# A change to a kernel

A Trainium2 kernel in raw Bass. Each change is traced through the code before it is run; then its result is given, and at the end why.

## The inputs

From the reference program:

~~~python
D_MODEL = 1024
BATCH = 1
SEQ = 1024
DEPTH = 1
DEC_BATCH = 8
DEC_SEQ = 8
PAST_LEN = 1024
PAGE_SIZE = 128
D_CONV = D_MODEL // 2
CONV_WIDTH = 3
N_HEADS = 8
HEAD_DIM = 64
D_ATT = N_HEADS * HEAD_DIM
D_FF = 4 * D_MODEL
Q_BLOCK = 128
RMS_EPS = 1e-6
SB_BIAS_INIT = -8.0
SPLIT_POINTS = (D_CONV, 2 * D_CONV, 3 * D_CONV,
                3 * D_CONV + D_ATT, 3 * D_CONV + 2 * D_ATT, 3 * D_CONV + 3 * D_ATT,
                3 * D_CONV + 3 * D_ATT + D_MODEL)
D_IN = 3 * D_CONV + 3 * D_ATT + 2 * D_MODEL
kernel_name = "hybrid_shortconv_stickbreaking_step"
_drawn_inputs = setup_inputs
def setup_inputs(seed: int = 0) -> dict:
    key = jax.random.key(seed)
    ks = jax.random.split(key, 20)
    n_pages = PAST_LEN // PAGE_SIZE
    n_used = DEC_BATCH * n_pages
    n_pool = n_used + n_used // 4
    f32 = jnp.float32
    x_prompt = jax.random.normal(ks[0], (BATCH, SEQ, D_MODEL), f32)
    x_sample = jax.random.normal(ks[1], (DEC_BATCH, DEC_SEQ, D_MODEL), f32)
    cache_k = jax.random.normal(ks[2], (DEPTH, n_pool, PAGE_SIZE, N_HEADS, HEAD_DIM), f32)
    cache_v = jax.random.normal(ks[3], (DEPTH, n_pool, PAGE_SIZE, N_HEADS, HEAD_DIM), f32)
    state_conv = jax.random.normal(ks[4], (DEPTH, DEC_BATCH, CONV_WIDTH - 1, D_CONV), f32)
    page_table = jax.random.permutation(ks[5], n_pool)[:n_used].astype(jnp.int32).reshape(DEC_BATCH, n_pages)
    norm1_w = 1.0 + 0.02 * jax.random.normal(ks[6], (DEPTH, D_MODEL), f32)
    w_in = jax.random.normal(ks[7], (DEPTH, D_MODEL, D_IN), f32) * D_MODEL ** -0.5
    conv_w = jax.random.normal(ks[8], (DEPTH, CONV_WIDTH, D_CONV), f32) * CONV_WIDTH ** -0.5
    w_proj_conv = jax.random.normal(ks[9], (DEPTH, D_CONV, D_MODEL), f32) * D_CONV ** -0.5
    w_proj_attn = jax.random.normal(ks[10], (DEPTH, D_ATT, D_MODEL), f32) * D_ATT ** -0.5
    att_bias = SB_BIAS_INIT + 0.1 * jax.random.normal(ks[16], (DEPTH, N_HEADS), f32)
    w_out = jax.random.normal(ks[11], (DEPTH, D_MODEL, D_MODEL), f32) * D_MODEL ** -0.5
    norm2_w = 1.0 + 0.02 * jax.random.normal(ks[12], (DEPTH, D_MODEL), f32)
    w_up = jax.random.normal(ks[13], (DEPTH, D_MODEL, D_FF), f32) * D_MODEL ** -0.5
    w_down = jax.random.normal(ks[14], (DEPTH, D_FF, D_MODEL), f32) * D_FF ** -0.5
    norm_f_w = 1.0 + 0.02 * jax.random.normal(ks[15], (D_MODEL,), f32)
    return {"x_prompt": x_prompt, "x_sample": x_sample, "cache_k": cache_k, "cache_v": cache_v,
            "state_conv": state_conv, "page_table": page_table, "norm1_w": norm1_w, "w_in": w_in,
            "conv_w": conv_w, "w_proj_conv": w_proj_conv, "w_proj_attn": w_proj_attn,
            "att_bias": att_bias, "w_out": w_out,
            "norm2_w": norm2_w, "w_up": w_up, "w_down": w_down, "norm_f_w": norm_f_w}
def setup_inputs(seed=0):
    import zlib
    import numpy as np
    out = dict(_drawn_inputs(seed))
    spreads = {}
    factors = {'cache_k': 5.94,
     'cache_v': 4.694,
     'w_proj_attn': 4.687,
     'att_bias': 8.0,
     'norm2_w': 3.39,
     'norm_f_w': 2.846}
    for name, (base, spread) in spreads.items():
        noise = np.random.default_rng([zlib.crc32(name.encode()), seed]).standard_normal(out[name].shape)
        drawn = base * np.exp(spread * noise) if base else spread * noise
        out[name] = __import__('jax').numpy.asarray(drawn.astype(out[name].dtype))
    for name, factor in factors.items():
        out[name] = (out[name] * factor).astype(out[name].dtype)
    return out
~~~

## The kernel

This version passes the check below. Parts that the changes do not touch are left out, as marked.

~~~python
from contextlib import ExitStack
import collections
import itertools
import concourse.bass as bass
from concourse import mybir
F32 = mybir.dt.float32
F32R = mybir.dt.float32r
I32 = mybir.dt.int32
ALU = mybir.AluOpType
ACT = mybir.ActivationFunctionType
P = 128
EPS = 1e-6
Z_MAX = 40.0
MASKED = -1e30
Q, K, V, C, U, B = range(6)
# ... lines 16 to 22 stand in the diff
def hybrid_layer(nc, x_prompt, x_sample, cache_k, cache_v, state_conv, page_table, norm1_w, w_in, conv_w,
                 w_proj_conv, w_proj_attn, att_bias, w_out, norm2_w, w_up, w_down, norm_f_w,
                 y_prompt, y_sample, k_prompt, v_prompt, conv_prompt, k_sample, v_sample, conv_sample):
    _, SEQ, D = x_prompt.shape
    NSEQ, NEW, _ = x_sample.shape
    _, N_POOL, PAGE, NH, HD = cache_k.shape
    N_PAGES = page_table.shape[1]
    DC = state_conv.shape[3]
    D_FF = w_up.shape[2]
    SMP = NSEQ * NEW
    NTOK = SEQ + SMP
    KT = D // P
    NB = SEQ // P
    NPAIR = NH * HD // P
    PAST = N_PAGES * PAGE
# ... lines 38 to 43 stand in the diff
    COL_GC, COL_GA = 3 * DC + 3 * NH * HD, 3 * DC + 3 * NH * HD + D
    xp = x_prompt.rearrange("o (a p) n -> p (o a) n", p=P)
# ... lines 46 to 48 left out
    ck = cache_k.rearrange("o n p h d -> (o n) p (h d)")
    cv = cache_v.rearrange("o n p h d -> (o n) p (h d)")
# ... lines 51 to 59 left out
    with ctx:
        cursor = [(nc.sbuf_base + 31) // 32 * 32]
        def place(name, shape, dt, at=None):
            size = 4
            for n in shape[1:]:
                size *= n
            off = cursor[0] if at is None else at
            if at is None:
                cursor[0] += (size + 31) // 32 * 32
# ... lines 69 to 78 stand in the diff
        AT_W2 = AT_CW + 3 * NPAIR
        N_COL = AT_W2 + KT
# ... lines 81 to 83 left out
        pages = place("pages", [1, NSEQ * N_PAGES], I32)
# ... lines 85 to 89 left out
        WIDE = KT * NTOK
# ... lines 91 to 100 left out
        br = place("br", [P, WIDE], F32)
# ... lines 102 to 133 left out
        qs = place("qs", [P, NPAIR * SMP], F32)
        ks = place("ks", [P, NPAIR * SMP], F32)
        vs = place("vs", [SMP, NPAIR * P], F32)
# ... lines 137 to 144 left out
        tl = [place(f"tl{s}", [P, GRAN * 2 * P], F32R) for s in range(NT)]
        stage = [place(f"stage{s}", [P, GRAN * P], F32) for s in range(2)]
        otmp = place("otmp", [P, 2 * P], F32)
        ends = place("ends", [P, NPAIR * N_END], F32)
        zc = [place(f"zc{s}", [P, SEQ], F32) for s in range(NZ)]
        assert cursor[0] <= r4
        kx.append(place("kx1", [P, NTOK], F32R))
        qz = [place(f"qz{h}", [P, SEQ], F32R) for h in range(2)]
# ... lines 153 to 160 stand in the diff
        swT = place("swT", [P, (N_PAGES + 1) * P], F32)
        end_rows = place("end_rows", [NPAIR * N_END, P], F32)
# ... lines 163 to 170 left out
        def blocks(t, n=P):
            return t.rearrange("p (k n) -> p k n", n=n)
        ps = ctx.enter_context(nc.psum_tensor("ps", [P, 8 * 512], F32))
# ... lines 174 to 180 left out
        def bank(b, a=0, e=512):
            return ps[:, b * 512 + a:b * 512 + e]
        ZB, TURN, AVB = 3, 5, 7
        SUM = (2, 7)
        credits = []
        def sem(name, credit=0):
            s = ctx.enter_context(nc.semaphore(name))
            if credit:
                credits.append((s, credit))
            return s
        consts_in = sem("consts_in")
        const_step = sem("const_step")
        w1_in, bias_in = sem("w1_in"), sem("bias_in")
# ... lines 194 to 219 left out
        conv_out, conv_in, qz_zero = sem("conv_out"), sem("conv_in"), sem("qz_zero")
        ends_made, ends_turned, end_rows_made, ends_out = (sem(n) for n in ("ends_made", "ends_turned", "end_rows_made", "ends_out"))
# ... lines 222 to 228 stand in the diff
        swt_made = sem("swt_made")
        so_full, so_copied, so_made = sem("so_full"), sem("so_copied"), sem("so_made")
# ... lines 231 to 259 left out
        order = []
# ... lines 261 to 321 left out
        def head_pair(i):
# ... lines 323 to 328 left out
            def dense_halves(n):
                seen = sum(work(m) for m in range(FIRST, n + 1))
                while n >= FIRST and len(late) < 2 * N_LATE and seen * 2 * N_LATE >= (len(late) + 1) * total * AHEAD:
                    half = len(late) % 2
# ... lines 333 to 375 left out
            else:
                half = [0]
# ... lines 378 to 418 left out
        beside = collections.defaultdict(list)
# ... lines 420 to 428 left out
        for j in range(NITER):
            last = j == NITER - 1
            for g in range(GRAN):
                beside[starts[j] + (2 * g + 3 if j == 0 else 4 * g + 5)].append(("s_logits", j, g))
            at = chain[j]
            beside[at].extend([("s_new", j), ("s_cap", j)])
            beside[at + 1].append(("s_softplus", j))
            beside[at + 2].append(("s_suffix", j))
            beside[at + 4].append(("s_weights", j))
            for t in range(3):
                beside[at + 6 + t].append(("s_turn_w", j, t))
# ... lines 440 to 446 stand in the diff
                    beside[at + after].append(("load", "k", j + 2, g))
            for n, after in enumerate((13, 15) if last else (15, 22)):
                beside[at + after].append(("s_out", j, n))
        over = chain[-1] + 12
        for k, after in enumerate((0, 1, 1, 2, 2, 3, 3, 4)):
            beside[over + after].append(("b_split", k))
        beside[over + 5].append(("b_split_sample",))
        beside[over + 2].append(("gates_back", 0))
        beside[over + 3].append(("gates_back", 1))
        beside[over + 7].append(("sigmoids", 0))
        for h in range(N_BESIDE, N_GATE):
# ... lines 458 to 464 stand in the diff
        FREED = [e for e in DENSE if e[1] not in (V, C)]
        free_no = {e: n for n, e in enumerate(FREED)}
        HIGH = [e for e in DENSE if e[1] in (Q, K)]
        high_no = {e: n for n, e in enumerate(HIGH)}
# ... lines 469 to 472 left out
        TURNS = [e for e in order if e[0] in ("k_out", "v_out", "turn")]
# ... lines 474 to 483 left out
        def chunk_read(eng, i, k, c):
            if k in (V, C):
                eng.wait_ge(dense_copied, i * 6 + 3 * (k - V) + c + 1)
            else:
                eng.wait_ge(dense_free, free_no[i, k, c] + 1 + 3)
        def bank_free(eng, i, k, c):
            if i == 0 and (k, c) in AFTER:
                chunk_read(eng, 0, *AFTER[k, c])
            elif i == 0 and k in (Q, K):
                pass
            elif k == Q:
# ... lines 495 to 507 stand in the diff
                eng.wait_ge(logits_done, group - 1)
        def key_use(j):
            return 0 if j == 0 else 2 * j - 1
        def value_use(j):
            return 2 * NITER - 1 if j == NITER - 1 else 2 * j + 2
        SB = 2 + SEQ
# ... lines 514 to 624 left out
        def _(sp_):
            def weight_tile(slot, views, wait):
                sp_.wait_ge(w_split, wait)
                apart(sp_)
                dst = blocks(raw[slot])
# ... lines 630 to 633 left out
            def load_x(n):
                b, z = X_LOADS[n]
                if b < NB:
                    sp_.dma_start(blocks(xr, D)[:, b:z, :], xp[:, b:z, :]).then_inc(x_in[n], 16)
                else:
                    sp_.dma_start(xr[0:SMP, NB * D:(NB + 1) * D], xs).then_inc(x_in[n], 16)
            def store_rows(i, tile, j):
# ... lines 641 to 644 left out
                if j < 2:
                    sp_.dma_start(prompt[:, j * GRAN:(j + 1) * GRAN, ds(i * P, P)], blocks(stage[s])).then_inc(stage_out[s], 16)
                else:
                    sp_.dma_start(sample[:, ds(i * P, P)], stage[s][0:SMP, 0:P]).then_inc(stage_out[s], 16)
            def in_tile(n):
# ... lines 650 to 653 left out
                    f, k = divmod(n - 6 * NPAIR, 2)
                    weight_tile(n % 2, halves(win, 0, f * P + (COL_GC, COL_GA)[k]), n + 1)
# ... lines 656 to 666 stand in the diff
                sp_.dma_start(gates[t], gst[t % 2][:, :]).then_inc(gate_out[t % 2], 16)
            def gates_back(f):
# ... lines 669 to 686 left out
            with nc.allow_non_contiguous_dma(reason="small constants"):
                sp_.dma_start(pages[:, :], page_table.rearrange("b n -> (b n)").rearrange("(o n) -> o n", o=1)).then_inc(consts_in, 16)
                sp_.dma_start(bias_p[:, :], att_bias.to_broadcast([P, NH])).then_inc(consts_in, 16)
# ... lines 690 to 693 left out
            for e in order:
                if e[0] in ("dense", "first_half") and e[3] == 0:
                    in_tile(e[1] * 6 + e[2] + 2)
                elif e[0] == "k_out":
                    store_rows(e[1], K, e[2])
                    if e[2] == 1 and 0 < e[1] <= 2:
                        chunk_read(sp_, e[1] - 1, B, 2)
                        apart(sp_)
                        sp_.dma_start(convs[e[1] - 1], br[:, home(e[1] - 1):home(e[1] - 1) + NTOK]).then_inc(conv_out, 16)
                elif e[0] == "v_out":
                    store_rows(e[1], V, e[2])
                elif e[0] == "gate":
                    _, t, c, half = e
                    if c == 0 and half == 0:
                        in_tile(6 * NPAIR + t + 2)
                    if c == 1 and half == 0 and t > 0:
# ... lines 710 to 718 stand in the diff
                    for i in range(2):
                        sp_.dma_start(br[:, b_source(i)], convs[i]).then_inc(conv_in, 16)
                elif e[0] == "gates_back":
                    gates_back(e[1])
                elif e[0] == "load":
# ... lines 724 to 739 stand in the diff
                in_tile(base + f)
                gates_back(f)
# ... lines 742 to 749 left out
            for n, tile in enumerate(TILES):
                sp_.wait_ge(w_split, 6 * NPAIR + 3 * KT + n + (n < 2))
                apart(sp_)
                for s, view in enumerate(tail_views(tile)):
                    dst = blocks(raw[n % 3])[:, s * 4:s * 4 + 4, :] if tile[0] == "up" else raw[n % 3][:, s * 512:s * 512 + 512]
                    sp_.dma_start(dst, view).then_inc(raw_in[n % 3], 16)
# ... lines 756 to 781 left out
        def _(pool):
# ... lines 783 to 786 left out
            def step(ins):
                steps[0] += 1
                ins.then_inc(const_step, 1)
                pool.wait_ge(const_step, steps[0])
# ... lines 791 to 814 left out
                split(0, t, None)
                split_lo(t, t)
# ... lines 817 to 836 stand in the diff
                split(1, s, (dense_done, dense_no[0, s, 2] + 1))
                split_lo(s, 2 + s)
# ... lines 839 to 873 left out
        def _(pe):
            mm, tr = nc.tensor.matmul, nc.tensor.transpose
# ... lines 876 to 908 left out
            def turn_bank(e):
                n = turn_no[e]
                if n >= 2:
                    was = TURNS[n - 2]
                    if was[0] == "turn":
                        pe.wait_ge(tl_made, w_no[was] + 1)
                    else:
                        pe.wait_ge(stage_made, was[1] * 6 + 3 * (was[0] == "v_out") + was[2] + 1)
                return TURN + n % 2
            def s_turn_bank(e):
# ... lines 919 to 935 stand in the diff
                    pe.wait_ge(w_split, i * 6 + k + 1 + 2)
                    bank_free(pe, i, k, c)
                    product(bank(c, 0, width_of(c)), wh[k % 2], wl[k % 2], range(KT), xh, xl, CH[c]).then_inc(dense_done, 1)
# ... lines 939 to 952 left out
                elif e[0] == "x_end":
                    pe.wait_ge(cols_in, 16 * N_COLS_IN)
                    tr(bank(ZB, 0, N_COL), col_rows[:, :], ident[0:N_COL, 0:N_COL]).then_inc(cols_turned, 1)
                elif e[0] == "gate":
                    _, t, c, half = e
# ... lines 958 to 984 left out
                elif e[0] == "k_out":
                    tb = turn_bank(e) * 512
# ... lines 987 to 992 left out
                elif e[0] == "v_out":
                    tb = turn_bank(e) * 512
# ... lines 995 to 1015 left out
                elif e[0] == "turn":
                    _, i, u, j = e
                    a, z = groups(u)[j]
                    tb = turn_bank(e)
# ... lines 1020 to 1024 left out
                elif e[0] == "av":
# ... lines 1026 to 1034 left out
                    for b in range(a, z):
# ... lines 1036 to 1038 left out
                        mm(bank(AVB, x, 2 * P), v, th[s][:, at + x:at + 2 * P], start=(b == 0), stop=False)
                        ins = mm(bank(AVB, x, 2 * P), v, tl[s][:, at + x:at + 2 * P], start=False, stop=(b == top))
                    ins.then_inc(turned_used, 1)
                elif e[0] == "p1_end":
                    p1_over(pe)
                    pe.wait_ge(ends_made, 2 * NPAIR)
# ... lines 1045 to 1078 stand in the diff
                    if t == 0:
                        pe.wait_ge(s_w, j + 1)
                    tb = s_turn_bank(e)
                    for b in range(GRAN * t, min(GRAN * (t + 1), N_PAGES + 1)):
                        m = P if b < N_PAGES else SMP
                        ins = tr(ps[0:m, tb * 512 + (b % GRAN) * P:tb * 512 + (b % GRAN) * P + P], zs_c[:, b * P:b * P + m], ident[:, :])
# ... lines 1085 to 1112 stand in the diff
                    tb = s_turn_bank(e)
                    tr(bank(tb, 0, P), so[n][:, :], ident[:, :]).then_inc(s_turned, 1)
            base = 6 * NPAIR + 2 * KT + 2
            for f in range(KT):
                pe.wait_ge(w_split, base + f + 1)
                for c in range(3):
                    d = 3 * f + c
                    if d < 2:
                        pe.wait_ge(so_made, 2 * NITER)
# ... lines 1122 to 1220 left out
        def _(act):
# ... lines 1222 to 1238 left out
            def evac(i, k, c):
                a, z = CH[c]
                src = bank(dense_bank(i, k, c), 0, (min(z, SEQ) if k == Q else z) - a)
# ... lines 1242 to 1281 left out
            for e in order:
# ... lines 1283 to 1307 left out
                elif e[0] in ("k_out", "v_out"):
# ... lines 1309 to 1316 left out
                    tb = (TURN + turn_no[e] % 2) * 512
# ... lines 1318 to 1336 left out
                elif e[0] == "turn":
# ... lines 1338 to 1344 left out
                    A(blocks(th[n % NT], 2 * P)[:, 0:z - a, x:x + P], blocks(bank(TURN + turn_no[e] % 2, 0, (z - a) * P)),
                      ACT.Copy).then_inc(th_made, 1)
                elif e[0] == "out":
# ... lines 1348 to 1353 left out
                    A(otmp[r, :], ps[o, AVB * 512:AVB * 512 + 2 * P], ACT.Copy).then_inc(otmp_made, 1)
                elif e[0] == "p1_end":
                    p1_over(act)
                    act.wait_ge(ends_turned, 1)
                    A(end_rows[:, :], ps[0:NPAIR * N_END, 2 * 512:2 * 512 + P], ACT.Copy).then_inc(end_rows_made, 1)
                    act.wait_ge(end_rows_made, 1)
                    for i in range(NPAIR):
# ... lines 1361 to 1373 stand in the diff
                    if k == 0:
                        act.wait_ge(so_full, 2 * NITER)
                        act.wait_ge(ends_out, 16 * 2 * NPAIR)
                        act.wait_ge(conv_in, 16 * 2)
                    A(bh[:, x], br[:, b_source(k)], ACT.Copy).then_inc(b_hi, 1)
                elif e[0] == "b_split_sample":
                    act.wait_ge(so_made, 2 * NITER)
                    A(b_sample(bh), b_sample(br), ACT.Copy).then_inc(b_hi, 1)
                elif e[0] == "sigmoids":
                    sigmoids(e[1])
                elif e[0] == "s_softplus":
                    j = e[1]
                    act.wait_ge(s_zc, j + 1)
                    A(sp_s[:, :], zs_c[:, :], ACT.Exp).then_inc(s_exp, 1)
                    act.wait_ge(s_exp, j + 1)
                    A(sp_s[:, :], sp_s[:, :], ACT.Ln, bias=1.0).then_inc(s_sp, 1)
                elif e[0] == "s_weights":
                    j = e[1]
                    act.wait_ge(s_arg, j + 1)
                    A(zs_c[:, :], zs_c[:, :], ACT.Exp).then_inc(s_w, 1)
                elif e[0] == "s_turn_w":
                    _, j, t = e
                    n, w = (P, 512) if t < 2 else (SMP, P)
# ... lines 1397 to 1403 stand in the diff
            gate_evac(6 * KT - 1)
            for f in range(KT):
                for c in range(3):
# ... lines 1407 to 1410 left out
                    A(mh[:, f * HW + a:f * HW + z], gb[2 * f % KT][:, a:z], ACT.Copy).then_inc(m_hi, 1)
            act.preload_act_table_set("sqrt_and_others")
            squares = 0
            for e in tail:
                if e[0] == "norm":
                    b = e[1]
                    n, r, x = rows_in(b), stat[b], xn_of(b)
                    own = x1[0:n, b * D:(b + 1) * D]
                    act.wait_ge(step_free, step_no[-1, b, 1] + 1 + 6)
                    if b == NB:
                        A(x[0:SMP, :], x1[SMP:P, b * D:(b + 1) * D], ACT.Copy).then_inc(low_moved, 1)
                        act.wait_ge(low_added, 1)
                    A(x[0:n, :], own, ACT.Square, accum_out=r[0:n, 0:1]).then_inc(n_squared, 1)
# ... lines 1424 to 1474 left out
        def _(v):
# ... lines 1476 to 1491 left out
            def evac(i, k, c):
                a, z = CH[c]
                src = bank(dense_bank(i, k, c), 0, z - a)
# ... lines 1495 to 1532 left out
            def b_evac(i, c):
# ... lines 1534 to 1538 left out
                V_.tensor_tensor(br[:, ds(at + a, z - a)], bank(c, 0, z - a), br[:, ds(at + a, z - a)], ALU.mult).then_inc(dense_free, 1)
            def conv(i, w):
                if w == 0:
                    return
                if w == 2:
                    V_.tensor_copy(ends[:, ds(i * 2 + AT_CW, 2)], vcu[:, SEQ:SEQ + 2]).then_inc(ends_made, 1)
                    V_.tensor_copy(ends[:, ds(i * N_OLD, N_OLD)].rearrange("p (b w) -> p b w", w=2),
                                   vcu[:, SB:NV].rearrange("p (b x) -> p b x", x=2 + NEW)[:, :, NEW:NEW + 2]).then_inc(ends_made, 1)
                outs, ins_, wc = taps(i, w)
                for q in range(2):
                    if w == 1:
                        v.wait_ge(tap_made, 2 * i + q + 1)
                    else:
                        v.wait_ge(conv_step, i * CONV_STEPS + 1 + q + 1)
# ... lines 1553 to 1565 stand in the diff
                    n = dense_no[e[1:]]
                    if n > 0:
# ... lines 1568 to 1570 left out
                elif e[0] == "x_block":
# ... lines 1572 to 1574 left out
                    V_.tensor_tensor(blocks(xl, NTOK)[:, :, b * P:b * P + n], blocks(ps[:, at:at + D])[:, :, 0:n],
                                     f32(blocks(xh, NTOK)[:, :, b * P:b * P + n]), ALU.subtract).then_inc(xl_done, 1)
# ... lines 1577 to 1604 left out
                elif e[0] == "low":
# ... lines 1606 to 1611 left out
                    V_.tensor_tensor(blocks(tl[s], 2 * P)[:, 0:z - a, x:x + P], blocks(bank(TURN + turn_no[turn] % 2, 0, (z - a) * P)),
                                     f32(blocks(th[s], 2 * P)[:, 0:z - a, x:x + P]), ALU.subtract).then_inc(tl_made, 1)
                elif e[0] == "v_split":
# ... lines 1615 to 1617 left out
                    if e[2] < 2:
                        src = stage[s][:, :].rearrange("p (b h d) -> p b h d", h=2, d=HD)
                        dst = vhl[:, e[2] * GRAN * 2 * P:(e[2] + 1) * GRAN * 2 * P].rearrange("p (b x d) -> p b x d", x=4, d=HD)
                        V_.tensor_copy(dst[:, :, 0:4:3, :], src).then_inc(vh_made, 1)
                        v.wait_ge(vh_made, i * 2 + e[2] + 1)
                        V_.tensor_tensor(dst[:, :, 1:3, :], src, f32(dst[:, :, 0:4:3, :]), ALU.subtract).then_inc(v_made, 1)
                    else:
                        V_.tensor_copy(vs[:, ds(i * P, P)], stage[s][0:SMP, 0:P]).then_inc(v_made, 1)
                elif e[0] == "out":
                    u = e[2]
                    h, t = UNIT[u]
                    r = slice(h * HD, h * HD + HD)
                    v.wait_ge(otmp_made, i * NB + u // 2 + 1)
                    V_.tensor_tensor(br[r, ds(i * NTOK + (4 * NTOK + t // 2 * (2 * P)), 2 * P)], ps[r, AVB * 512:AVB * 512 + 2 * P],
# ... lines 1632 to 1657 stand in the diff
                elif e[0] == "b_split":
                    x = b_part(e[1])
                    v.wait_ge(b_hi, e[1] + 1)
                    V_.tensor_tensor(bl[:, x], br[:, b_source(e[1])], f32(bh[:, x]), ALU.subtract).then_inc(b_lo, 1)
                elif e[0] == "b_split_sample":
                    v.wait_ge(b_hi, KT + 1)
                    V_.tensor_tensor(b_sample(bl), b_sample(br), f32(b_sample(bh)), ALU.subtract).then_inc(b_lo, 1)
                elif e[0] == "s_suffix":
# ... lines 1666 to 1668 left out
                    V_.tensor_tensor_scan(rev, rev, rev, 0.0, ALU.add, ALU.bypass).then_inc(s_suffix, 1)
                    v.wait_ge(s_suffix, j + 1)
                    V_.tensor_tensor(zs_c[:, :], zs_c[:, :], sp_s[:, :], ALU.subtract).then_inc(s_arg, 1)
# ... lines 1672 to 1683 stand in the diff
                v.wait_ge(m_hi, d + 1)
                m, e = gb[2 * f % KT], min(z, SEQ)
                ins = V_.tensor_tensor(ml[:, f * SEQ + a:f * SEQ + e], m[:, a:e], f32(mh[:, f * HW + a:f * HW + e]), ALU.subtract)
# ... lines 1687 to 1689 left out
            for d in range(3 * KT):
# ... lines 1691 to 1694 left out
                V_.tensor_tensor(gc, bank(2 + 2 * (d % 2), 0, z - a), gc, ALU.mult).then_inc(gated_c, 1)
                V_.tensor_tensor(ga, bank(3 + 2 * (d % 2), 0, z - a), ga, ALU.mult).then_inc(gated_a, 1)
# ... lines 1697 to 1700 left out
                V_.tensor_tensor(gc, gc, ga, ALU.add).then_inc(m_made, 1)
# ... lines 1702 to 1797 left out
def kernel(**inputs):
# ... lines 1799 to 1801 left out
    xp, xs, page = inputs["x_prompt"].shape, inputs["x_sample"].shape, inputs["cache_k"].shape
    dc = inputs["state_conv"].shape[3]
    paged = (1, xp[0], xp[1] // page[2], page[2], page[3], page[4])
    new = (1, xs[0], xs[1], page[3], page[4])
# ... lines 1806 to 1818 left out
~~~

## The check

Each version is built for the chip and then run in the instruction-level simulator with its race detector on. The run must end, and the outputs must be finite and agree with the reference within bounds. A version can fail by a data race, a semaphore race, a deadlock, NaN or inf, wrong values, a read of memory that it has not written, or a refusal by the build. The simulator fills memory that was never written with NaN and refuses most reads of bytes that still belong to an earlier tile.

## Change 1, to the kernel above

~~~diff
--- before.py
+++ after.py
@@ -16,7 +16,7 @@
 GRAN = 4
 N_CONST = 2
 N_COLS_IN = 6
-N_IDENT, N_EARLY, N_STEPS = 2, 5, 78
+N_IDENT, N_EARLY, N_STEPS = 2, 5, 76
 CONV_STEPS = 5
 def ds(start, size):
     return bass.ds(start, size)
@@ -38,6 +38,7 @@
     KEYS = PAST + SMP
     NQ = D_FF // D
     NITER = NSEQ // 2
+    HALF = NH * HD // 2
     assert PAGE == P and 2 * HD == P and DC == NPAIR * P and NB == 8 and PAST == 8 * P and 2 * NEW * NSEQ == P
     CH = [(0, 364), (364, 728), (728, NTOK)]
     COL = {Q: 3 * DC, K: 3 * DC + D // 2, V: 3 * DC + D, C: DC, U: 2 * DC, B: 0}
@@ -69,10 +70,11 @@
             return nc.alloc_sbuf_tensor_at(name, shape, dt, offset=off)
         ident = place("ident", [P, P], F32)
         ones = place("ones", [P, P], F32)
+        TILE = 4 * NEW
         diag_cap = place("diag_cap", [P, P], F32)
-        new_cap = place("new_cap", [P, NITER * SMP], F32)
+        new_cap = place("new_cap", [P, 2 * SMP], F32)
         bias_p = place("bias_p", [P, NH], F32)
-        bias_s = place("bias_s", [P, 1], F32)
+        bias_s = place("bias_s", [P, 2], F32)
         N_OLD = 2 * NSEQ
         N_END = 2 + 2 * NSEQ
         AT_CW = NPAIR * N_OLD
@@ -153,8 +155,8 @@
         assert cursor[0] <= nc.sbuf_usable_end, cursor[0] - nc.sbuf_usable_end
         cursor[0] = scratch
         cache = [place(f"cache{s}", [P, GRAN * NPAIR * P], F32) for s in range(4)]
-        TILE = 4 * NEW
-        qblk = place("qblk", [P, 2 * NPAIR * TILE], F32)
+        qblk = place("qblk", [P, 4 * 2 * TILE], F32)
+        qpad = place("qpad", [P, NH * TILE], F32)
         kct = [place(f"kct{s}", [P, NPAIR * 512], F32) for s in range(2)]
         zs_c = place("zs_c", [P, KEYS], F32)
         sp_s = place("sp_s", [P, KEYS], F32)
@@ -222,7 +224,7 @@
         page_in = [sem(f"page_in{s}") for s in range(4)]
         qblk_zero, qblk_made = sem("qblk_zero"), sem("qblk_made")
         s_turned = sem("s_turned")
-        kct_act, kct_dve = sem("kct_act"), sem("kct_dve")
+        kct_made, qpad_zero, qpad_made = sem("kct_made"), sem("qpad_zero"), sem("qpad_made")
         logits_done, sums_done = sem("logits_done"), sem("sums_done")
         new_z_read, s_zc = sem("new_z_read"), sem("s_zc")
         s_exp, s_sp, s_suffix, s_arg, s_w = (sem(n) for n in ("s_exp", "s_sp", "s_suffix", "s_arg", "s_w"))
@@ -440,7 +442,7 @@
             for g, after in enumerate((9, 10, 11, 12) if last else (10, 12, 16, 19)):
                 beside[at + after].append(("sums", j, g))
                 if g % 2:
-                    beside[at + after].append(("s_new_sum", j, g // 2))
+                    beside[at + after].append(("s_copy", j, g // 2))
                 if j == NITER - 2:
                     beside[at + after].append(("load", "v", j + 1, g))
                 elif not last:
@@ -458,7 +460,7 @@
             order.append(next(gate_half))
             order.extend(beside.pop(h, ()))
         assert not beside
-        S_TURNS = [e for e in order if e[0] in ("page", "s_turn_w", "s_new", "s_out")]
+        S_TURNS = [e for e in order if e[0] in ("s_turn_w", "s_new", "s_out")]
         s_no = {e: n for n, e in enumerate(S_TURNS)}
         DENSE = [e[1:] for e in order if e[0] in ("dense", "first_half")]
         dense_no = {e: n for n, e in enumerate(DENSE)}
@@ -495,13 +497,8 @@
                 eng.wait_ge(dense_free, i * 12 + c + 1)
             else:
                 chunk_read(eng, i, k - 1, c)
-        def by_dve(t):
-            return t % 2 == 1
         def kct_copied(eng, j, t):
-            if by_dve(t):
-                eng.wait_ge(kct_dve, j * (2 * GRAN) + (t + 1) // 2)
-            else:
-                eng.wait_ge(kct_act, j * (2 * GRAN) + t // 2 + 1)
+            eng.wait_ge(kct_made, j * 4 * GRAN + t + 1)
         def kct_free(eng, j, t):
             group = j * GRAN + t // GRAN
             if group >= 2:
@@ -656,11 +653,21 @@
                 else:
                     f = n - 6 * NPAIR - 2 * KT
                     weight_tile(n % 2, [wpc[:, 0:4, ds(f * P, P)], wpa[:, 0:4, ds(f * P, P)]], n + 1)
-            def page_group(j, g, src, use):
-                numbers = [sp_.value_load(pages[0:1, ds(j * (2 * N_PAGES) + g * GRAN + n, 1)]) for n in range(GRAN)]
-                for n, page in enumerate(numbers):
-                    sp_.dma_start(cache[g][:, n * NPAIR * P:(n + 1) * NPAIR * P].rearrange("p (o n) -> p o n", o=1),
-                                  src[ds(page, 1), :, :].rearrange("o p n -> p o n")).then_inc(page_in[g], 16)
+            def key_group(j, g):
+                b, c = j // 2, j % 2 * (HALF)
+                for q in range(2):
+                    numbers = [sp_.value_load(pages[0:1, ds((4 * b + a) * N_PAGES + 2 * g + q, 1)]) for a in range(4)]
+                    for a, page in enumerate(numbers):
+                        sp_.dma_start(cache[g][a * 32:a * 32 + 32, q * 2 * 512:(q + 1) * 2 * 512].rearrange("p (k c) -> p k c", k=4),
+                                      ck[ds(page, 1), :, c:c + HALF].rearrange("o (k p) c -> p (o k) c", p=32)).then_inc(page_in[g], 16)
+            def value_group(j, g):
+                b, c = j // 2, j % 2 * (HALF)
+                for q in range(2):
+                    numbers = [sp_.value_load(pages[0:1, ds((4 * b + g) * N_PAGES + 4 * q + a, 1)]) for a in range(4)]
+                    for a, page in enumerate(numbers):
+                        at = (4 * q + a) * (HALF)
+                        sp_.dma_start(cache[g][:, at:at + HALF].rearrange("p (o n) -> p o n", o=1),
+                                      cv[ds(page, 1), :, c:c + HALF].rearrange("o p n -> p o n")).then_inc(page_in[g], 16)
             def gate_store(t):
                 sp_.wait_ge(gate_free, 3 * t + 3)
                 apart(sp_)
@@ -710,9 +717,9 @@
                         gate_store(t - 1)
                 elif e[0] == "p1_end":
                     with nc.allow_non_contiguous_dma(reason="small constants"):
-                        for n in range(P // NEW):
-                            sp_.dma_start(bias_s[n * NEW:(n + 1) * NEW, :],
-                                          att_bias[:, n // 4 * 2 + n % 2:n // 4 * 2 + n % 2 + 1].to_broadcast([NEW, 1])).then_inc(bias_in, 16)
+                        for h in range(NH):
+                            sp_.dma_start(bias_s[h % 4 * TILE:(h % 4 + 1) * TILE, h // 4:h // 4 + 1],
+                                          att_bias[:, h:h + 1].to_broadcast([TILE, 1])).then_inc(bias_in, 16)
                     sp_.wait_ge(consts_in, 16 * N_CONST)
                     p1_over(sp_)
                     sp_.wait_ge(conv_out, 16 * 2)
@@ -724,16 +731,16 @@
                     _, what, j, g = e
                     if what == "k":
                         if j == 1:
-                            sp_.wait_ge(s_turned, s_no["page", 0, GRAN * g + GRAN - 1] + 1)
+                            kct_copied(sp_, 0, GRAN * g + GRAN - 1)
                         elif j >= 2:
                             sp_.wait_ge(sums_done, (j - 2) * GRAN + g + 1)
-                        page_group(j, g, ck, key_use(j))
+                        key_group(j, g)
                     else:
                         if j < NITER - 1:
-                            sp_.wait_ge(s_turned, s_no["page", j + 1, GRAN * g + GRAN - 1] + 1)
+                            kct_copied(sp_, j + 1, GRAN * g + GRAN - 1)
                         else:
                             sp_.wait_ge(sums_done, (j - 1) * GRAN + g + 1)
-                        page_group(j, g, cv, value_use(j))
+                        value_group(j, g)
             gate_store(2 * KT - 1)
             base = 6 * NPAIR + 2 * KT
             for f in range(2, KT):
@@ -817,20 +824,20 @@
             def cap_of(n):
                 return ones[:, n * NEW:(n + 1) * NEW]
             for m in range(P // NEW):
-                n = m // 2 % 2
-                cap = cap_of(n) if m in (0, 2) else cap_of(2)
+                n = m % 4
+                cap = cap_of(n) if m < 4 else cap_of(4)
                 step(g.memset(cap, 0.0))
                 step(g.affine_select(out=cap, in_=cap, compare_op=ALU.is_gt, fill=1.0, base=-NEW * m,
                                      pattern=[[-1, NEW]], channel_multiplier=1))
                 step(g.affine_select(out=cap, in_=cap, compare_op=ALU.is_ge, fill=1.0, base=NEW - 1 + NEW * m,
                                      pattern=[[0, NEW]], channel_multiplier=-1))
-                if m not in (0, 2):
+                if m >= 4:
                     step(g.tensor_tensor(cap_of(n), cap_of(n), cap, ALU.mult))
-            step(g.tensor_scalar(ones[:, 0:2 * NEW], ones[:, 0:2 * NEW], MASKED, Z_MAX, ALU.mult, ALU.add))
+            step(g.tensor_scalar(ones[:, 0:4 * NEW], ones[:, 0:4 * NEW], MASKED, Z_MAX, ALU.mult, ALU.add))
             step(g.memset(new_cap[:, :], MASKED))
-            for j in range(NITER):
-                for n in range(2):
-                    at = j * SMP + (2 * j + n) * NEW
+            for b in range(2):
+                for n in range(4):
+                    at = b * SMP + (4 * b + n) * NEW
                     step(g.tensor_copy(new_cap[:, at:at + NEW], cap_of(n)))
             step(g.memset(ones[:, :], 1.0))
             for s in range(2):
@@ -919,17 +926,13 @@
                 n = s_no[e]
                 if n >= 2:
                     was = S_TURNS[n - 2]
-                    if was[0] == "page":
-                        kct_copied(pe, was[1], was[2])
-                    elif was[0] == "s_turn_w":
+                    if was[0] == "s_turn_w":
                         pe.wait_ge(swt_made, was[1] * 3 + was[2] + 1)
                     elif was[0] == "s_new":
                         pe.wait_ge(new_z_read, was[1] + 1)
                     else:
                         pe.wait_ge(so_made, was[1] * 2 + was[2] + 1)
                 return TURN + n % 2
-            def own_queries(n, p):
-                return qblk[:, (n * NPAIR + p) * TILE:(n * NPAIR + p + 1) * TILE]
             for e in order:
                 if e[0] == "dense":
                     _, i, k, c = e
@@ -1045,34 +1048,31 @@
                     tr(ps[0:NPAIR * N_END, 2 * 512:2 * 512 + P], ends[:, :], ident[:, :]).then_inc(ends_turned, 1)
                     pe.wait_ge(ks_made, NPAIR)
                     pe.wait_ge(v_made, 3 * NPAIR)
-                elif e[0] == "page":
-                    _, j, t = e
-                    g, a = t // GRAN, t % GRAN
-                    if a == 0:
-                        pe.wait_ge(page_in[g], key_use(j) * 64 + 64)
-                    tb = s_turn_bank(e)
-                    for p in range(NPAIR):
-                        ins = tr(bank(tb, p * P, (p + 1) * P), cache[g][:, (a * NPAIR + p) * P:(a * NPAIR + p + 1) * P], ident[:, :])
-                    ins.then_inc(s_turned, 1)
                 elif e[0] == "s_logits":
                     _, j, g = e
-                    n, half = g // 2, g % 2
-                    kct_copied(pe, j, GRAN * g + GRAN - 2)
                     kct_copied(pe, j, GRAN * g + GRAN - 1)
                     if g == 0:
                         if j:
                             pe.wait_ge(s_zc, j)
-                        pe.wait_ge(qblk_made, j * 4 + 4)
-                    for p in range(NPAIR):
-                        ins = mm(ps[p * TILE:(p + 1) * TILE, (ZB + half) * 512:(ZB + half + 1) * 512], own_queries(n, p),
-                                 kct[g % 2][:, p * 512:(p + 1) * 512], start=(n == 0), stop=(n == 1))
+                        pe.wait_ge(qblk_made, (j + 1) * 16)
+                    keys = kct[g % 2][:, :].rearrange("p (m c x) -> p c m x", m=8, c=8)
+                    at = ZB * 512 + g * 2 * P
+                    for f in range(2):
+                        for h in range(4):
+                            own = (h * 2 + f) * TILE
+                            ins = mm(ps[h * TILE:(h + 1) * TILE, at:at + 2 * P], qblk[:, own:own + TILE], keys[:, h * 2 + f, :, :],
+                                     start=(f == 0), stop=(f == 1))
                     ins.then_inc(logits_done, 1)
                 elif e[0] == "s_new":
+                    j = e[1]
+                    if j % 2 == 0:
+                        pe.wait_ge(qpad_made, j + 2)
                     tb = s_turn_bank(e)
-                    for n in range(2):
-                        for p in range(NPAIR):
-                            ins = mm(ps[p * TILE:(p + 1) * TILE, tb * 512:tb * 512 + SMP], own_queries(n, p), ks[:, p * SMP:(p + 1) * SMP],
-                                     start=(n == 0), stop=(n == 1))
+                    for h in range(4):
+                        head = j % 2 * 4 + h
+                        own = head * TILE
+                        ins = mm(ps[h * TILE:(h + 1) * TILE, tb * 512:tb * 512 + SMP], qpad[:, own:own + TILE],
+                                 ks[:, head // 2 * SMP:(head // 2 + 1) * SMP], start=True, stop=True)
                     ins.then_inc(s_turned, 1)
                 elif e[0] == "s_turn_w":
                     _, j, t = e
@@ -1085,28 +1085,27 @@
                     ins.then_inc(s_turned, 1)
                 elif e[0] == "sums":
                     _, j, g = e
-                    n, half = g // 2, g % 2
-                    if n == 0:
-                        pe.wait_ge(swt_made, j * 3 + half + 1)
-                    if half == 0 and j:
+                    n = g // 2
+                    if g == 0:
+                        pe.wait_ge(swt_made, j * 3 + 3)
+                    if g % 2 == 0 and j:
                         pe.wait_ge(so_copied, j * 2 - 1 + n)
-                    if half == 0 and n == 0 and j == 0:
+                    if g == 0 and j == 0:
                         pe.wait_ge(end_rows_made, 1)
-                    pe.wait_ge(page_in[g], value_use(j) * 64 + 64)
-                    for a in range(GRAN):
-                        for p in range(NPAIR):
-                            at = (half * GRAN + a) * P + p * TILE
-                            ins = mm(ps[p * TILE:(p + 1) * TILE, SUM[n] * 512:SUM[n] * 512 + P], swT[:, at:at + TILE],
-                                     cache[g][:, (a * NPAIR + p) * P:(a * NPAIR + p + 1) * P], start=(half == 0 and a == 0), stop=False)
+                    pe.wait_ge(page_in[g], value_use(j) * 128 + 128)
+                    to = SUM[n] * 512 + g % 2 * HD
+                    for t in range(N_PAGES):
+                        for h in range(4):
+                            at, c = t * P + h * TILE, t * 4 * HD + h * HD
+                            ins = mm(ps[h * TILE:(h + 1) * TILE, to:to + HD], swT[:, at:at + TILE], cache[g][:, c:c + HD],
+                                     start=(t == 0), stop=False)
                     ins.then_inc(sums_done, 1)
-                elif e[0] == "s_new_sum":
-                    _, j, n = e
-                    pe.wait_ge(swt_made, j * 3 + 3)
-                    for p in range(NPAIR):
-                        at = N_PAGES * P + p * TILE
-                        ins = mm(ps[p * TILE:(p + 1) * TILE, SUM[n] * 512:SUM[n] * 512 + P], swT[0:SMP, at:at + TILE], vs[:, p * P:(p + 1) * P],
+                    for h in range(4):
+                        at, c = N_PAGES * P + h * TILE, (j % 2 * 4 + h) * HD
+                        ins = mm(ps[h * TILE:(h + 1) * TILE, to:to + HD], swT[0:SMP, at:at + TILE], vs[:, c:c + HD],
                                  start=False, stop=True)
-                    ins.then_inc(so_full, 1)
+                    if g % 2:
+                        ins.then_inc(so_full, 1)
                 elif e[0] == "s_out":
                     _, j, n = e
                     pe.wait_ge(so_copied, j * 2 + n + 1)
@@ -1361,13 +1360,6 @@
                         new, own = AT_CW + i * 2, i * N_OLD
                         act.dma_start(cp[:, i * P:(i + 1) * P], end_rows[new:new + 2, :]).then_inc(ends_out, 16)
                         act.dma_start(cs[:, i * P:(i + 1) * P], end_rows[own:own + N_OLD, :]).then_inc(ends_out, 16)
-                elif e[0] == "page":
-                    _, j, t = e
-                    if not by_dve(t):
-                        kct_free(act, j, t)
-                        act.wait_ge(s_turned, s_no[e] + 1)
-                        A(blocks(kct[t // GRAN % 2][:, :], 512)[:, :, t % GRAN * P:(t % GRAN + 1) * P],
-                          blocks(bank(TURN + s_no[e] % 2)), ACT.Copy).then_inc(kct_act, 1)
                 elif e[0] == "b_split":
                     k = e[1]
                     x = b_part(k)
@@ -1397,7 +1389,7 @@
                     tb = (TURN + s_no[e] % 2) * 512
                     act.wait_ge(s_turned, s_no[e] + 1)
                     A(swT[0:n, t * 512:t * 512 + w], ps[0:n, tb:tb + w], ACT.Copy).then_inc(swt_made, 1)
-                elif e[0] == "s_new_sum":
+                elif e[0] == "s_copy":
                     _, j, n = e
                     act.wait_ge(so_full, j * 2 + n + 1)
                     A(so[n][:, :], ps[:, SUM[n] * 512:SUM[n] * 512 + P], ACT.Copy).then_inc(so_copied, 1)
@@ -1553,13 +1545,19 @@
                     V_.scalar_tensor_tensor(out=outs[q], in0=ins_[q], scalar=wc, in1=outs[q], op0=ALU.mult,
                                             op1=ALU.add).then_inc(conv_step, 1)
             def own_q(j):
-                for n in range(2):
+                b, c = j // 2, j % 2 * 2
+                for h in range(2):
+                    for f in range(2):
+                        r = slice(h * HD + f * 32, h * HD + f * 32 + 32)
+                        for a in range(4):
+                            dst = qblk[a * 32:a * 32 + 32, :].rearrange("p (w h f x) -> p w h f x", w=2, h=2, f=2)[:, :, h, f, a * NEW:(a + 1) * NEW]
+                            src = blocks(qs[r, :], SMP)[:, c:c + 2, (4 * b + a) * NEW:(4 * b + a + 1) * NEW]
+                            V_.tensor_copy(dst, src).then_inc(qblk_made, 1)
+                if j % 2 == 0:
                     for h in range(2):
                         r = slice(h * HD, h * HD + HD)
-                        own = n * 2 * NEW + h * NEW
-                        dst = qblk[r, n * NPAIR * TILE:(n + 1) * NPAIR * TILE].rearrange("p (w x) -> p w x", x=TILE)[:, :, own:own + NEW]
-                        src = qs[r, :].rearrange("p (w x) -> p w x", x=SMP)[:, :, ds(j * (2 * NEW) + n * NEW, NEW)]
-                        V_.tensor_copy(dst, src).then_inc(qblk_made, 1)
+                        V_.tensor_copy(qpad[r, :].rearrange("p (w h x) -> p w h x", w=NPAIR, h=2)[:, :, h, :],
+                                       blocks(qs[r, :], SMP)[:, :, b * TILE:(b + 1) * TILE]).then_inc(qpad_made, 1)
             for e in order:
                 i = e[1] if len(e) > 1 else 0
                 if e[0] in ("dense", "first_half"):
@@ -1632,26 +1630,28 @@
                                      otmp[r, :], ALU.add).then_inc(o_made, 1)
                 elif e[0] == "p1_end":
                     p1_over(v)
-                    v.wait_ge(bias_in, 16 * (P // NEW))
+                    v.wait_ge(bias_in, 16 * NH)
                     v.wait_ge(const_step, N_STEPS)
                     V_.memset(qblk[:, :], 0.0).then_inc(qblk_zero, 1)
                     v.wait_ge(qblk_zero, 1)
                     v.wait_ge(qs_made, NPAIR)
+                    V_.memset(qpad[:, :], 0.0).then_inc(qpad_zero, 1)
+                    v.wait_ge(qpad_zero, 1)
                     own_q(0)
                 elif e[0] == "page":
                     _, j, t = e
-                    if by_dve(t):
-                        kct_free(v, j, t)
-                        v.wait_ge(s_turned, s_no[e] + 1)
-                        V_.tensor_copy(blocks(kct[t // GRAN % 2][:, :], 512)[:, :, t % GRAN * P:(t % GRAN + 1) * P],
-                                       blocks(bank(TURN + s_no[e] % 2))).then_inc(kct_dve, 1)
+                    g, a = t // GRAN, t % GRAN
+                    kct_free(v, j, t)
+                    if a == 0:
+                        v.wait_ge(page_in[g], key_use(j) * 128 + 128)
+                    V_.transpose(kct[g % 2][:, a * 512:(a + 1) * 512], cache[g][:, a * 512:(a + 1) * 512]).then_inc(kct_made, 1)
                 elif e[0] == "s_cap":
                     j = e[1]
                     new = "s_new", j
                     v.wait_ge(s_turned, s_no[new] + 1)
-                    V_.scalar_tensor_tensor(out=zs_c[:, PAST:KEYS], in0=bank(TURN + s_no[new] % 2, 0, SMP), scalar=bias_s[:, 0:1],
-                                            in1=new_cap[:, ds(j * SMP, SMP)], op0=ALU.add, op1=ALU.min).then_inc(new_z_read, 1)
-                    V_.tensor_scalar(zs_c[:, 0:PAST], ps[:, ZB * 512:ZB * 512 + PAST], bias_s[:, 0:1], Z_MAX,
+                    V_.scalar_tensor_tensor(out=zs_c[:, PAST:KEYS], in0=bank(TURN + s_no[new] % 2, 0, SMP), scalar=bias_s[:, j % 2:j % 2 + 1],
+                                            in1=new_cap[:, j // 2 * SMP:(j // 2 + 1) * SMP], op0=ALU.add, op1=ALU.min).then_inc(new_z_read, 1)
+                    V_.tensor_scalar(zs_c[:, 0:PAST], ps[:, ZB * 512:ZB * 512 + PAST], bias_s[:, j % 2:j % 2 + 1], Z_MAX,
                                      ALU.add, ALU.min).then_inc(s_zc, 1)
                     if j + 1 < NITER:
                         own_q(j + 1)
@@ -1672,12 +1672,13 @@
                 elif e[0] == "s_out":
                     _, j, n = e
                     v.wait_ge(s_turned, s_no[e] + 1)
-                    for h in range(2):
-                        r = slice(h * HD, h * HD + HD)
-                        own = n * 2 * NEW + h * NEW
-                        src = bank(TURN + s_no[e] % 2, 0, P)[r, :].rearrange("p (w x) -> p w x", x=TILE)[:, :, own:own + NEW]
-                        dst = blocks(br[r, :], NTOK)[:, NPAIR:2 * NPAIR, ds(j * (2 * NEW) + (SEQ + n * NEW), NEW)]
-                        ins = V_.tensor_copy(dst, src)
+                    c = NPAIR + j % 2 * 2
+                    for a in range(2):
+                        q = 2 * n + a
+                        turned = bank(TURN + s_no[e] % 2, 0, P)[a * HD:a * HD + HD, :].rearrange("p (w h q x) -> p w h q x", w=2, h=2, q=4)
+                        for h in range(2):
+                            to = SEQ + (j // 2 * 4 + q) * NEW
+                            ins = V_.tensor_copy(blocks(br[h * HD:h * HD + HD, :], NTOK)[:, c:c + 2, to:to + NEW], turned[:, :, h, q, :])
                     ins.then_inc(so_made, 1)
             def m_low(d):
                 f, (a, z) = d // 3, CH[d % 3]
~~~

### Trace

1. The hunks in order.
- `N_STEPS` 78 to 76. `HALF` = 256.
- `TILE` = 32 moves up. `new_cap` becomes [P,128] and `bias_s` [P,2].
- `qblk` stays at 256 columns with a new meaning. `qpad` [P,256] is new.
- `kct_act`/`kct_dve` become `kct_made`. `qpad_zero` and `qpad_made` are new.
- The event `s_new_sum` becomes `s_copy`. `page` leaves `S_TURNS`, so banks 5 and 6 alternate differently.
- SP: `key_group`, `value_group`, eight bias DMAs, new waits before loads.
- Pool: the cap loop.
- PE: page transposes removed; logits, `s_new` and sums rewritten.
- ACT: page copies removed.
- DVE: `own_q`, `V_.transpose` into `kct`, `s_cap` indices, `s_out`.

2. Pool count. Old: 16*3 + 14 multiplies = 62, then 1 + 1 + 8 + 1 = 73, leaving 5 elsewhere for 78. New: 48 + 12 = 60, then 11, giving 71, plus 5 = 76. `N_STEPS` agrees. The temporary `cap_of(4)` uses columns 32:40 of `ones`, and m = 0..3 initialise caps 0..3 before any multiply. The scale covers columns 0:32. The copies place cap n at b*64 + (4b+n)*8; the last is 64+56 = 120, ending at 128. Rows m with m%4 = n are rows h*32+n*8, the new row order. This closes.

3. Key load. For j=0, g=0, q=0, a=3: partitions 96:128, columns 0:1024 as [32,4,256]. The source view is [32,4,256] of page entry 3*8+0. The `(o k)` merge has strides 128*512 and 32*512 with k=4, so it is one regular stride. For j=3, g=3, q=1, a=3: b=1, c=256, index 7*8+7 = 63, the last of 64 entries. Partitions are stepped only by dim 0 on the SBUF side. Each group issues 8 DMAs, 128 increments, and DVE waits `key_use(j) * 128 + 128`.

4. Does `V_.transpose` give the layout the matmul wants? The Trainium skill's VectorE page says the DVE transposes independent 32x32 blocks and does not span them. Cache row a*32+p, column m*256+cb*32+d becomes `kct` row a*32+d, column m*256+cb*32+p. Four calls of 512 columns cover 2048 = 8*8*32. `keys[:, h * 2 + f, :, :]` is then [128,8,32]: dimension f*32+d of head h, for sequence a on partition block a. m = q*4+k, so the 256 columns are keys q*128+k*32+p in natural order. Both operands are F32 in SBUF.

5. Queries. `own_q` writes rows a*32.., columns w,h,f at a*8..a*8+8. Own column (head*2+f)*32 matches head = 2w+h. The source rows h*64+f*32 start at 0, 32, 64 or 96 with 32 partitions. All other positions keep the awaited memset zero, since every j writes the same positions. The result row h*32+a*8+x therefore sees only sequence a's keys. Increments are 16 per j, against the wait `(j + 1) * 16`.

6. Logits banks. `at` = 3*512+g*256: g=0,1 in bank 3, g=2,3 in bank 4, no crossing. Each head writes one quadrant. f=0 starts and f=1 accumulates on the same columns. Does g=1's start damage g=0? By the PSUM page it clears only bits, and g=0 has ended, so its data stays. j>0 waits `s_zc` at g=0 before overwriting what DVE reads.

7. `kct` reuse. Group G uses slot G%2 and waits `logits_done >= G-1`, which means group G-2 is finished. `kct_made` for j=3, t=15 is 64 = 3*16+15+1. There is one DVE increment stream, so no wait is met by another engine's increment. For the first reuse, page t=8 of j=0 waits `logits_done >= 1`, and logits 0 sits at starts+3. The placement of `page` is left out. The old copy engines waited on the same count at the same events, so the printed lines show no new cycle.

8. `cache[g]` reuse. Uses run k0=0, k1=1, v0=2, k2=3, v1=4, k3=5, v2=6, v3=7. k1 waits for the transposes of j=0, v0 for those of j=1, k2 for sums 0, v1 for transposes of j=2, k3 for sums 1, v2 for transposes of j=3, v3 for sums 2. Every overwrite follows the previous reader. `sums_done` is attached to the last matmul reading `cache[g]`; MATMULs complete in program order (TensorE page).

9. `qpad`. `own_q(0)` writes after the awaited zero; `own_q(2)` runs inside `s_cap` 1, after `s_turned` for `s_new` 1. j=0 waits 2 and j=2 waits 4, with two increments per rewrite. j=1 and j=3 reuse it. Head 7 reads `qpad` columns 224:256 with `ks` block 3, and the other head's rows are zero. The same `s_turned` wait protects `qblk`, because the logits of j precede `s_new` j on PE.

10. Turn banks. Each j gives `s_new`, three `s_turn_w`, two `s_out`. The second next turn waits on `new_z_read`, `swt_made` or `so_made` of the one two back. The first two take banks 5 and 6 without a wait. Phase 1 also used these; `p1_over(pe)` stands before them, its body left out, and the old first pages relied on the same point.

11. Cap and bias. DMA h fills rows (h%4)*32, column h//4; 8*16 = 128 equals `16 * NH`. `s_cap` takes column j%2 and cap block j//2. Only in0 is PSUM.

12. Sums. `value_group` puts sequence 4b+g, page 4q+a at column (4q+a)*256. Sums read t*256+h*64, with weights at t*128+h*32. g=0 and g=1 fill columns 0:64 and 64:128 of bank 2; g=2,3 do so in bank 7. g=1's start comes after g=0's final new-key matmul, so no open group loses its bits. The new-key matmul adds onto the same 64 columns whose bits are set. g=0 waits `swt_made` j*3+3; `s_turn_w` 2 is at +8 and sums start at +9 or +10. For reuse, n=0 waits `so_copied` 2j-1 and n=1 waits 2j, the previous copies of each bank. `so_full` increments twice per j, matching `s_copy`.

13. Does `s_out` choose the right rows? Transposed `so[n]` has partition a*64+d for sequence 2n+a, and columns (w h q x). It takes q=2n+a, dropping the cross-sequence products. The target is block 4+(j%2)*2+w, column 1024+(4b+q)*8. For j=3, n=1, a=1: q=7 within the eight sequences, ending at 1088 = NTOK. All 8 heads by 8 sequences are covered once over four j. Each copy has one PSUM input, so the shift between halves meets no two-input rule.

14. Space. `qpad` adds 1024 bytes to the scratch area and `new_cap` frees 512 below it. The base and the closing assertion are left out, so the total cannot be formed.

15. Forecast. No fault follows from the printed lines. The riskiest access is the DVE transpose of `cache` into `kct`. It is closed by `page_in[g], key_use(j) * 128 + 128`, by `kct_free`, and by the block algebra of step 4. The residue is a builder limit on that transpose or the unseen space total. A pass is expected.

Verdict before the run: it passes the check (chance of passing: 82 in 100).

### Result

The version failed with a data race.

~~~text
RaceCondition: Single-core race (core 0)
WRITE(kct1_146) without proper synchronization with prior op READ(ends_131) which is PE instruction #2842, but this WRITE is only synchronized with PE instructions through #2817.
Prior Instruction I-7898 :  PE Matmult wait:S[ends_made]>=8 out=[dt.float32@ps_set+1024:[[4096, 72], [1, 128]]] in=[dt.float32@ident_49_set:[[128, 128], [1, 128]], dt.float32@ends_131_set:[[72, 128], [1, 72]]] start_tensor_calc=True stop_tensor_calc=True is_transpose=True tile_size=(128, 128) tile_position=(0, 0)  update:S[ends_turned]++1
Current Instruction I-18463 : DVE StreamTranspose out=[dt.float32@kct1_146_set+512:[[2048, 128], [1, 512]]] in=[dt.float32@cache1_140_set+512:[[2048, 128], [1, 512]]]  update:S[kct_made]++1
~~~

## Trying a fix

The write is DVE's `V_.transpose` into `kct[1]`, columns 512:1024: the first such page is j=0, t=5 (g=1, a=1). The prior operation is PE's `tr(...)` of `ends` at `p1_end`, #2842, which increments `ends_turned`. The scratch tile `kct1` lies over `ends`. DVE has seen PE only through #2817, likely by `p1_over(v)`, before that transpose. Formerly each DVE page copy waited on `s_turned` from a PE page transpose issued after the `ends` transpose. Change 1 replaced this by `page_in`, which counts DMAs, while `kct_free` waits for nothing in groups 0 and 1. DVE must wait for `ends_turned` to reach 1. Waiting in its `p1_end` covers every page and also the `qblk` and `qpad` memsets; only ACT waits for it now.

~~~diff
--- before.py
+++ after.py
@@ -1631,4 +1631,5 @@
                 elif e[0] == "p1_end":
                     p1_over(v)
+                    v.wait_ge(ends_turned, 1)
                     v.wait_ge(bias_in, 16 * NH)
                     v.wait_ge(const_step, N_STEPS)
~~~

`ends_turned` is incremented by the reading transpose itself, so all later DVE scratch writes follow that read. PE needs `ends_made` at 8 first; those increments are DVE's own and likely all precede its `p1_end`, so a deadlock is unlikely. No count or space changes. The remaining risk is a second overlap or bank hazard once ordered through the removed page transposes and copies, with left-out phase-1 users of that memory. A pass is more likely than not. Chance of passing: 80 in 100.

The patched version passed the check.

The run confirms that the missing order was DVE after PE's read of `ends`, and the check reports no second fault; the patched version was not run on a chip. The patch cures the fault. It gives up a possible overlap of that read with the `qblk` and `qpad` memsets and `own_q(0)`; for the reported pair, a wait at the first `page` on DVE would also do. That `p1_over(v)` gives the earlier order is a guess at left-out lines. That the old page transposes stood after `p1_end` on PE is also inferred, because the lines that place the `page` events of j=0 are left out.

## Why change 1 failed

The deciding rule comes from the message: a write needs synchronization with the prior read of those bytes. The overview page of the Trainium skill calls unsynced access to the same memory by different engines a real hazard. Before the change, PE's page transposes came after its read of `ends`, and both copy engines waited for them. A chip could therefore store wrong convolution state if DVE gets ahead; not run.

The trace in hindsight. Step 7 stopped short. It treated `kct` only as a ring reused against itself and said "The old copy engines waited on the same count at the same events". That was true of `kct_free`, but it omitted the second wait in each removed copy, `wait_ge(s_turned, s_no[e] + 1)`.

Step 1 listed "page transposes removed" and no step asked what else their increment ordered. Step 14 mentioned the scratch area only for its size, not as an overlay. Step 15 named the right access, the DVE transpose into `kct`, but wrongly called it closed: `kct_free` waits for nothing in groups 0 and 1, and `page_in` counts only DMAs.

The printed code offered the path: `ends` is placed before `cursor[0] = scratch`, `kct` after it, and the `p1_end` branch on PE reads `ends` after `p1_over(pe)`. The exact overlap needs unprinted placements, but it was visible that the DVE `page` branch no longer waited for PE in groups 0 and 1. The layout of step 4 and the reuse order of step 8 hold, and the patched version keeps both.

To carry over. When a change removes a semaphore wait, list everything that the wait ordered, beyond the data it was written for. For buffers laid over earlier ones, check the first write of each against the last reads and writes of the old tenants, beyond reuse within the ring.
